# A change to a kernel

A Trainium2 kernel in raw Bass for eight cores. Each change is traced through the code before it is run; then its result is given, and at the end why.

## The inputs

From the reference program:

~~~python
D_MODEL = 1024
BATCH = 16
SEQ = 2048
DEPTH = 2
HEAD_DIM_A = 64
N_HEADS_A = 6
D_A = N_HEADS_A * HEAD_DIM_A
HEAD_DIM_B = 96
N_HEADS_B = 4
D_B = N_HEADS_B * HEAD_DIM_B
POOL_WINDOWS = (2, 4, 8, 16)
N_GROUPS_C = len(POOL_WINDOWS)
GROUP_DIM_C = 64
D_C = N_GROUPS_C * GROUP_DIM_C
D_MIX = D_A + D_B + D_C
D_IN = 2 * D_A + 2 * D_B + D_C
CONV_WIDTH = 31
CHUNK = 128
D_FF = ((8 * D_MODEL // 3 + 255) // 256) * 256
RMS_EPS = 1e-6
LN_EPS = 1e-5
kernel_name = "hybrid_conv_gmlp_pool_block"
def setup_inputs(seed: int = 0) -> dict:
    key = jax.random.key(seed)
    ks = jax.random.split(key, 20)
    n = lambda k, shape, s: jax.random.normal(k, shape, jnp.float32) * s
    L = DEPTH
    return {
        "x": n(ks[0], (BATCH, SEQ, D_MODEL), 1.0),
        "norm1_g": 1.0 + n(ks[1], (L, D_MODEL), 0.02),
        "w_in": n(ks[2], (L, D_MODEL, D_IN), D_MODEL ** -0.5),
        "conv_w": n(ks[3], (L, CONV_WIDTH, D_A), CONV_WIDTH ** -0.5),
        "conv_b": n(ks[4], (L, D_A), 0.01),
        "conv_ln_g": 1.0 + n(ks[5], (L, D_A), 0.02),
        "conv_ln_b": n(ks[6], (L, D_A), 0.01),
        "w_pw": n(ks[7], (L, D_A, D_A), D_A ** -0.5),
        "sg_ln_g": 1.0 + n(ks[8], (L, D_B), 0.02),
        "sg_ln_b": n(ks[9], (L, D_B), 0.01),
        "w_s": n(ks[10], (L, N_HEADS_B, CHUNK, CHUNK), CHUNK ** -0.5),
        "b_s": 1.0 + n(ks[11], (L, N_HEADS_B, CHUNK), 0.02),
        "w_pool": n(ks[12], (L, N_GROUPS_C, GROUP_DIM_C, GROUP_DIM_C), GROUP_DIM_C ** -0.5),
        "pool_scale": 1.0 + n(ks[13], (L, D_C), 0.02),
        "w_out": n(ks[14], (L, D_MIX, D_MODEL), D_MIX ** -0.5),
        "norm2_g": 1.0 + n(ks[15], (L, D_MODEL), 0.02),
        "w_gate_up": n(ks[16], (L, D_MODEL, 2 * D_FF), D_MODEL ** -0.5),
        "w_down": n(ks[17], (L, D_FF, D_MODEL), D_FF ** -0.5),
        "final_g": 1.0 + n(ks[18], (D_MODEL,), 0.02),
    }
~~~

## The kernel

This version passes the check below. Parts that the changes do not touch are left out, as marked.

~~~python
from collections import deque
import numpy as np
import concourse.bass as bass
import concourse.mybir as mybir
from concourse.bass_utils import run_bass_kernel_spmd
F32 = mybir.dt.float32
BF16 = mybir.dt.bfloat16
AF = mybir.ActivationFunctionType
ALU = mybir.AluOpType
D = 1024
S = 2048
NT = 512
NJ = S // NT
DA = 384
DB = 384
DC = 256
# ... lines 17 to 21 left out
NBLK = S // TB
NI = 8
NG = DA // NI
# ... lines 25 to 55 left out
class Prog:
# ... lines 57 to 61 left out
    def buf(self, *key, rng=None, grp=None):
# ... lines 63 to 74 left out
        elif rng is not None:
            assert b.rng == rng, (key, b.rng, rng)
        return b
    def add(self, engname, fn, reads=(), writes=(), dma=False, final=False):
        e = self.eng[engname]
        deps = {}
        def need(tok):
            if tok is None:
                return
            k, v = tok
            if deps.get(k, 0) < v:
                deps[k] = v
        for b in reads:
            need(b.w)
            for o in b.ov:
                need(o.w)
        for b in writes:
            need(b.w)
            for t in b.r.items():
                need(t)
            for o in b.ov:
                need(o.w)
                for t in o.r.items():
                    need(t)
        if dma:
# ... lines 100 to 104 left out
            if prev:
                need((k, prev))
# ... lines 107 to 122 left out
        e.ops.append((fn, waits, tok, dma))
        ws = set(id(b) for b in writes)
        for b in writes:
            b.w = tok
            b.r = {}
        for b in reads:
# ... lines 129 to 134 left out
    def emit(self, nc):
        keys = set()
        for e in self.eng.values():
            for fn, waits, tok, dma in e.ops:
                keys.add(tok[0])
                for k, v in waits:
                    keys.add(k)
# ... lines 142 to 145 left out
        with nc.Block() as block:
            def mk(e):
                def body(eh):
                    for fn, waits, tok, dma in e.ops:
# ... lines 150 to 152 left out
                        ins.then_inc(sems[tok[0]], 16 if dma else 1)
# ... lines 154 to 167 left out
def build_program(nseq=2, depth=2):
    nc = bass.Bass("TRN2", target_bir_lowering=False)
    P = Prog()
    L = depth
    def din(name, shape):
        return nc.dram_tensor(name, list(shape), F32, kind="ExternalInput").ap()
    x_d = din("x", [nseq, S, D])
    w_a_d = din("w_a", [L, 128, 8, 2 * DA])
    w_uv_d = din("w_uv", [L, 128, 8, 2 * DB])
    w_z_d = din("w_z", [L, 128, 8, DC])
    conv_t_d = din("conv_t", [L, 128, NG * ND * TB])
    conv_b_d = din("conv_b", [L, 32, DA])
    w_pw_d = din("w_pw", [L, 128, 3, DA])
    sg_ln_g_d = din("sg_ln_g", [L, DB])
    sg_ln_b_d = din("sg_ln_b", [L, DB])
    w_s_d = din("w_s", [L, 128, 4, 128])
    w_pool_d = din("w_pool", [L, 128, 2, 128])
    w_out_d = din("w_out", [L, 128, 8, D])
    w_gu_d = din("w_gate_up", [L, NF // 2, 128, 2, 8, 256])
    w_down_d = din("w_down", [L, 128, NF, D])
    pv_d = din("pvec", [128, L, NPV])
    final_g_d = din("final_g", [D])
    out_d = nc.dram_tensor("out", [nseq, S, D], F32, kind="ExternalOutput").ap()
    wod = [nc.dram_tensor("wod%d" % i, [128, 5, D], BF16, kind="Internal").ap() for i in range(L)]
    yd = [nc.dram_tensor("yd%d" % i, [S, DA], BF16, kind="Internal").ap() for i in range(2)]
# ... lines 193 to 215 left out
    pv = alloc("pv", [128, L, NPV], F32)
# ... lines 217 to 221 left out
    r1 = alloc("r1", [128, 16], F32)
    r2 = alloc("r2", [128, 16], F32)
# ... lines 224 to 236 left out
        def b(self, *tag, lo=0, n=None, grp=None):
            n = self.nb - lo if n is None else n
            return B(self.name, *tag, rng=(self.off + lo, self.off + lo + n), grp=grp)
# ... lines 240 to 245 left out
    woB = AT("woB", 12288, [128, 2, D], BF16)
    xb = [AT("xb%d" % j, 28672 + 8192 * j, [128, 8, NT], BF16) for j in range(NJ)]
    h2T = [AT("h2T%d" % j, 28672 + 8192 * j, [128, 8, NT], BF16) for j in range(NJ)]
    ybT = [AT("ybT%d" % j, 28672 + 8192 * j, [128, 3, NT], BF16) for j in range(NJ)]
    yc = [AT("yc%d" % j, 28672 + 8192 * j + 4096, [128, 2, NT], BF16) for j in range(NJ)]
# ... lines 251 to 258 left out
    pp = AT("pp", 94208, [128, 4, DC], BF16)
    y2 = AT("y2", 98304, [128, NBLK + 2, NG], BF16)
# ... lines 261 to 265 left out
    vconv = AT("vconv", 120000, [128, NG, ND, TB], BF16)
    ug = AT("ug", 110784, [128, 4, DB], BF16)
    vg = AT("vg", 113856, [128, 4, DB], F32)
    vn2 = [AT("vn%d" % i, (120000, 126144)[i], [128, 4, DB], BF16) for i in range(2)]
    ybt = AT("ybt", 123072, [128, 4, DB], BF16)
    sgB = AT("sgB", 129216, [128, 2, DB], F32)
    sqa = [AT("sqa%d" % i, (129216, 130240, 131264, 133056)[i], [128, NT], BF16) for i in range(4)]
    cb32 = AT("cb32", 132288, [32, DA], BF16)
    wpf = AT("wpf", 96256, [128, 2, 128], F32)
# ... lines 275 to 281 stand in the diff
    osA = [AT("osA%d" % i, o, [128, D], F32) for i, o in enumerate((114688, 118784, 122880, 86016, 90112))]
    osB = [AT("osB%d" % i, o, [128, D], F32) for i, o in enumerate((77824, 81920, 86016, 90112, 104640))]
    osF = [AT("osF%d" % i, 28672 + 4096 * i, [128, D], F32) for i in range(8)]
    quads = [nc.alloc_psum_tensor("quad%d" % i, [128, 2048], F32) for i in range(2)]
    banks = [quads[i // 4][:, 512 * (i % 4):512 * (i % 4) + 512] for i in range(8)]
    bank_rr = [0]
    def next_bank():
        for _ in range(8):
            i = bank_rr[0] % 8
# ... lines 291 to 303 left out
    def dma(q, out, in_, reads=(), writes=(), final=False):
        return P.add(q, lambda e, out=out, in_=in_: e.dma_start(out=out, in_=in_), reads=reads, writes=writes,
                     dma=True, final=final)
    def mm(out, pairs, reads, writes, first=True, last=True):
# ... lines 308 to 313 left out
        return P.add("tensor", fn, reads=reads, writes=writes)
    def mms(groups, reads, writes):
# ... lines 316 to 322 left out
        return P.add("tensor", fn, reads=reads, writes=writes)
    def transposes(items, reads, writes):
# ... lines 325 to 329 left out
        return P.add("tensor", fn, reads=reads, writes=writes)
    def act_op(out, in_, func, reads, writes, scale=None, bias=None):
        def fn(e, out=out, in_=in_, func=func, scale=scale, bias=bias):
            kw = {}
            if scale is not None:
                kw["scale"] = scale
            if bias is not None:
                kw["bias"] = bias
            return e.activation(out=out, in_=in_, func=func, **kw)
        return P.add("scalar", fn, reads=reads, writes=writes)
    def vec(fn, reads, writes):
        return P.add("vector", fn, reads=reads, writes=writes)
    def pool(fn, reads, writes):
        return P.add("gpsimd", fn, reads=reads, writes=writes)
    def tt(out, in0, in1, op, reads, writes, eng="vector"):
        return P.add(eng, lambda e, out=out, in0=in0, in1=in1, op=op: e.tensor_tensor(out=out, in0=in0, in1=in1, op=op),
                     reads=reads, writes=writes)
    def ts(out, in0, s1, s2, op0, op1, reads, writes, eng="vector"):
# ... lines 348 to 351 left out
        return P.add(eng, fn, reads=reads, writes=writes)
    def stt(out, in0, scalar, in1, op0, op1, reads, writes):
        return vec(lambda e, out=out, in0=in0, scalar=scalar, in1=in1, op0=op0, op1=op1:
                   e.scalar_tensor_tensor(out=out, in0=in0, scalar=scalar, in1=in1, op0=op0, op1=op1),
                   reads=reads, writes=writes)
    bg = deque()
    lo = deque()
    nq = deque()
    hq = deque()
    done = set()
    def push(fn, tag=None, q=None):
        (bg if q is None else q).append((fn, tag))
    def pop(q):
        fn, tag = q.popleft()
        fn()
        if tag is not None:
            done.add(tag)
    pace = [0, 1, 1]
    def tick(n=1):
        for _ in range(n):
            if bg:
                pop(bg)
        pace[0] += 1
        if lo and pace[0] % pace[2] < pace[1]:
            pop(lo)
    def need(tag):
        while tag not in done:
            pop(bg)
    def need_lo(tag):
        while tag not in done:
            pop(lo)
    def pop_h():
        fn, tag, cond = hq[0]
        if cond is not None and cond not in done:
            return False
        hq.popleft()
        fn()
        if tag is not None:
            done.add(tag)
        return True
    def need_h(tag):
# ... lines 393 to 404 stand in the diff
        while lo:
            pop(lo)
    bC = B("consts")
    bPV = B("pv")
    def pvc(l, i):
        return pv[:, l, i:i + 1]
    def bxT(k, j):
        return B("xT", k, j)
    def bxb(j, k):
# ... lines 414 to 418 left out
    def x_dma(s, j, eng="sync"):
        for q in range(4):
            tb = 4 * j + q
            xs = xstage[min(s, 1)][j][q]
            dma(eng, xs[:], x_d[s, tb * 128:(tb + 1) * 128, :], [], [xs.b()])
    def load_w_a(l):
        dma("gpsimd", w_a[:, :, DA:2 * DA], w_a_d[l, :, :, DA:2 * DA], [], [w_a.b(1, grp="w_a")])
        dma("gpsimd", w_a[:, :, 0:DA], w_a_d[l, :, :, 0:DA], [], [w_a.b(0, grp="w_a")])
    def load_w_rest(s, l):
        dma("gpsimd", w_uv[:, :, DB:2 * DB], w_uv_d[l, :, :, DB:2 * DB], [], [w_uv.b(1, grp="w_uv")])
        dma("gpsimd", w_uv[:, :, 0:DB], w_uv_d[l, :, :, 0:DB], [], [w_uv.b(0, grp="w_uv")])
        dma("gpsimd", w_z[:], w_z_d[l], [], [w_z.b()])
        if s == 0:
            dma("gpsimd", w_pw[:], w_pw_d[l], [], [B("w_pw")])
        dma("gpsimd", wsT[:], w_s_d[l], [], [B("wsT")])
# ... lines 434 to 436 left out
    def load_conv(l):
        dma("gpsimd", vconv[:].rearrange("p g d t -> p (g d t)"), conv_t_d[l], [], [vconv.b()])
    def wo_b(i, h):
        if i == 3:
            return woB.b()
        return woA.b(i, h, lo=(0, 6144, 10240)[i], n=(6144, 4096, 2048)[i], grp="wo%d" % i)
    def load_wo(s, l):
        ha = [wo_b(0, 0), wo_b(0, 1)]
        hc = [wo_b(1, 0), wo_b(1, 1)]
        if s == 0:
            dma("gpsimd", woA[:, 0:3, :], w_out_d[l, :, 0:3, :], [], ha)
            dma("sync", wpf[:], w_pool_d[l], [], [wpf.b()])
            dma("gpsimd", woA[:, 3:5, :], w_out_d[l, :, 3:5, :], [], hc)
        else:
            dma("sync", woA[:, 0:3, :], wod[l][:, 0:3, :], [B("wod", l, 0)], ha)
            dma("sync", woA[:, 3:5, :], wod[l][:, 3:5, :], [B("wod", l, 1)], hc)
        dma("gpsimd", woA[:, 5, :], w_out_d[l, :, 5, :], [], [wo_b(2, 0)])
    def fuse_a(h):
        hs = slice(512 * h, 512 * h + 512)
        got = []
        for ci in range(3):
            bk, bb = next_bank()
            mm(bk[:], [(w_pw[:, mk, ci * 128:(ci + 1) * 128], woA[:, mk, hs]) for mk in range(3)],
               [B("w_pw"), wo_b(0, h)], [bb])
            got.append((bk, bb))
        for ci, (bk, bb) in enumerate(got):
            act_op(woA[:, ci, hs], bk[:], AF.Copy, [bb], [wo_b(0, h)])
    def fuse_c(l, h):
        hs = slice(512 * h, 512 * h + 512)
        if h == 0:
            for m in range(2):
                ts(wpl[:, m, :], wpf[:, m, :], pvc(l, PV_PS + m), None, ALU.mult, None, [wpf.b(), bPV], [B("wpl")])
        got = []
        for m in range(2):
            bk, bb = next_bank()
            mm(bk[:], [(wpl[:, m, :], woA[:, 3 + m, hs])], [B("wpl"), wo_b(1, h)], [bb])
            got.append((bk, bb))
        for m, (bk, bb) in enumerate(got):
            act_op(woA[:, 3 + m, hs], bk[:], AF.Copy, [bb], [wo_b(1, h)])
    def keep_wo(l):
        dma("sync", wod[l][:, 0:3, :], woA[:, 0:3, :], [wo_b(0, 0), wo_b(0, 1)], [B("wod", l, 0)])
        dma("sync", wod[l][:, 3:5, :], woA[:, 3:5, :], [wo_b(1, 0), wo_b(1, 1)], [B("wod", l, 1)])
    def ring_b(slot, h):
        return ring[slot][h].b()
    def load_ring(l, fp, slot):
        for h in range(2):
            dma("gpsimd", ring[slot][h][:], w_gu_d[l, fp, :, h], [], [ring_b(slot, h)])
    def wd_t(ci):
        return wd1 if ci == len(CHUNKS) - 1 else wd0
    def load_wd(l, ci):
        f0, nf = CHUNKS[ci]
        dma("gpsimd", wd_t(ci)[:, 0:nf, :], w_down_d[l, :, f0:f0 + nf, :], [], [bwd(ci)])
    def bwd(ci):
        return wd_t(ci).b()
    x_dma(0, 0)
    pool(lambda e: e.memset(identF[:], 1.0), [], [bC])
    pool(lambda e: e.affine_select(out=identF[:], in_=identF[:], pattern=[[-1, 128]], compare_op=ALU.is_equal,
                                   fill=0.0, base=0, channel_multiplier=1), [bC], [bC])
    pool(lambda e: e.tensor_copy(out=identb[:], in_=identF[:]), [bC], [bC])
    pool(lambda e: e.memset(onesb[:], 1.0), [], [bC])
    pool(lambda e: e.memset(mhalf[:], -0.5), [], [bC])
# ... lines 498 to 505 stand in the diff
                                   fill=0.0, base=0, channel_multiplier=1), [bC2], [bC2])
    pool(lambda e: e.affine_select(out=M8[:], in_=M8[:], pattern=[[TB, NI]], compare_op=ALU.is_ge,
# ... lines 508 to 513 stand in the diff
                              allow_small_or_imprecise_dtypes=True), [], [B("bw")])
        T = dF[:, 0, :]
        for g, w in enumerate((2, 4, 8, 16)):
            pool(lambda e, w=w: e.memset(T, 1.0 / w), [], [bC3])
            pool(lambda e: e.affine_select(out=T, in_=T, pattern=[[1, 128]], compare_op=ALU.is_ge, fill=0.0,
                                           base=0, channel_multiplier=-1), [bC3], [bC3])
            pool(lambda e, w=w: e.affine_select(out=T, in_=T, pattern=[[-1, 128]], compare_op=ALU.is_ge, fill=0.0,
                                                base=w - 1, channel_multiplier=1), [bC3], [bC3])
            tt(band[:, g, :], T, identF[:], ALU.subtract, [bC, bC3], [bC3], eng="gpsimd")
            pool(lambda e, w=w, g=g: e.memset(bandp[:, g, :], 1.0 / w), [], [bC3])
# ... lines 524 to 527 left out
    def band_vec():
        bb_ = B("bw")
        for g, w in enumerate((2, 4, 8, 16)):
            ts(bw[:, g, :], bw[:, g, :], float(w), None, ALU.min, None, [bb_], [bb_])
        vec(lambda e: e.reciprocal(out=bw, in_=bw), [bb_], [bb_])
        for g, w in enumerate((2, 4, 8, 16)):
            ts(bw[:, g, :], bw[:, g, :], 1.0 / w, None, ALU.subtract, None, [bb_], [bb_])
        pool(lambda e: e.affine_select(out=bw, in_=bw, pattern=[[0, 4], [1, 32]], compare_op=ALU.is_ge, fill=0.0,
                                       base=0, channel_multiplier=-1), [bb_], [bb_])
    def band_fin():
        bb_ = B("bw")
# ... lines 539 to 545 stand in the diff
        def sq(k):
            i = sq_rr[0] % len(sqa)
            sq_rr[0] += 1
            sqs[k] = i
            act_op(sqa[i][:], xT[:, k, jc(j)], AF.Square, [bxT(k, j)], [sqa[i].b()])
        def add(p):
            a, b = sqs[2 * p], sqs[2 * p + 1]
            tt(sqr[p % 2][:], sqa[a][:], sqa[b][:], ALU.add, [sqa[a].b(), sqa[b].b()], [B("sqr", p % 2)])
        def stat(p):
            if p == 0:
                st["bk"], st["bb"] = next_bank()
            bk, bb = st["bk"], st["bb"]
            def fn(e, bk=bk, p=p):
                ins = None
                for q in range(4):
                    ins = e.matmul(bk[:, q:q + 1], sqr[p % 2][:, q * 128:(q + 1) * 128], ocS[:, 0:1],
                                   start=(p == 0 and q == 0), stop=(p == 3), skip_group_check=True)
# ... lines 563 to 569 stand in the diff
                       scale=pvc(l, PV_G1 + k))
        def fin():
# ... lines 572 to 591 stand in the diff
            bk, bb = next_bank()
            transposes([(bk[:, q * 128:(q + 1) * 128], xs[q][:, k * 128:(k + 1) * 128], identF[:])
                        for q in range(4)], [xs[q].b() for q in range(4)] + [bC], [bb])
            if k % 2 == 0:
                act_op(xT[:, k, jc(j)], bk[:], AF.Copy, [bb], [bxT(k, j)])
            else:
                vec(lambda e, bk=bk, k=k: e.tensor_copy(out=xT[:, k, jc(j)], in_=bk[:]), [bb], [bxT(k, j)])
        for k in range(8):
            push(lambda k=k: f(k))
    def fin_store(s, j, stages):
        br = B("r", "rF", j)
        def f(q, hf):
# ... lines 604 to 612 left out
            if hf == 1:
                dma("sync", out_d[s, tb * 128:(tb + 1) * 128, :], os_[:],
                    [os_.b(0, lo=0, n=2048), os_.b(1, lo=2048, n=2048)], [], final=True)
        for q in range(4):
            for hf in range(2):
                push(lambda q=q, hf=hf: f(q, hf))
    def pre(s, j):
        if s > 0:
            fin_store(s - 1, j, osA if j < 2 else osB)
# ... lines 622 to 628 stand in the diff
        return y2.b(u, i, lo=(2 + 32 * u) * NG * 2, n=32 * NG * 2, grp="y2")
    def toep_b(b, i):
        return toep.b(b, i, lo=3072 * b, n=3072, grp="toep")
    def xc_b(b):
        return [xc.b(b, 0, lo=0, n=12288, grp="xc"), xc.b(b, 1, lo=61440, n=12288, grp="xc")]
    xcv = xc[:, :, 0:3072].rearrange("p h (t c) -> p h t c", c=DA)
    def xct(t):
        return xcv[:, t // 8, t % 8, :]
    def A(s, l, j, n=1):
        need(("r1", s, l, j))
        yt = ytok[j % 2]
        for q in range(4):
            tc_ = slice(q * 128, (q + 1) * 128)
            rc = r1[:, 4 * j + q:4 * j + q + 1]
            br = B("r", "r1", j)
            rd = [bxb(j, k) for k in range(8)]
            bk, bb = next_bank()
            mm(bk[:, 0:DA], [(xb[j][:, k, tc_], w_a[:, k, DA:2 * DA]) for k in range(8)],
               rd + [w_a.b(1, grp="w_a")], [bb])
            sg = sig[q % 2]
            act_op(sg[:], bk[:, 0:DA], AF.Sigmoid, [bb, br], [sg.b()], scale=rc)
            tick(n)
            tick(n)
            bk, bb = next_bank()
            mm(bk[:, 0:DA], [(xb[j][:, k, tc_], w_a[:, k, 0:DA]) for k in range(8)],
               rd + [w_a.b(0, grp="w_a")], [bb])
            stt(yt[:, q, :], bk[:, 0:DA], rc, sg[:], ALU.mult, ALU.mult, [bb, br, sg.b()],
                [yt.b(q, lo=768 * q, n=768)])
            tick(n)
            tick(n)
        ydt = yd[s % 2]
        byd = B("yd", s % 2, j)
        dma("sync", ydt[j * NT:(j + 1) * NT, :].rearrange("(q p) c -> p q c", p=128), yt[:],
            [yt.b(q, lo=768 * q, n=768) for q in range(4)], [byd])
        src = ydt.rearrange("(b t) (i g) -> i t b g", t=TB, i=NI)
# ... lines 664 to 674 stand in the diff
                    if i % 2 == 0:
                        ts(o, v, M8[:, i:i + 1], None, ALU.mult, None, [vconv.b(), bC2], wr)
                    else:
                        act_op(o, v, AF.Copy, [vconv.b(), bC2], wr, scale=M8[:, i:i + 1])
                push(f, None, lo)
    def cb_load(l):
        dma("sync", cbf[:], conv_b_d[l], [], [cbf.b()])
    def cb_closures(l):
        bf, br_, bm, bo = cbf.b(), cbr.b(), cbm.b(), cb32.b()
        def f0():
            vec(lambda e: e.tensor_copy(out=cbm[:], in_=cbf[:]), [bf], [bm])
            ts(cb32[:], cbm[:], identF[0:32, 0:1], None, ALU.mult, None, [bm, bC], [bo])
            tt(cbr[:], cbf[:], cbm[:], ALU.subtract, [bf, bm], [br_])
        def f1():
            vec(lambda e: e.tensor_copy(out=cbm[:], in_=cbr[:]), [br_], [bm])
            stt(cb32[:], cbm[:], identF[0:32, 1:2], cb32[:], ALU.mult, ALU.add, [bm, bC, bo], [bo])
            tt(cbr[:], cbr[:], cbm[:], ALU.subtract, [br_, bm], [br_])
        def f2():
            vec(lambda e: e.tensor_copy(out=cbm[:], in_=cbr[:]), [br_], [bm])
            stt(cb32[:], cbm[:], identF[0:32, 2:3], cb32[:], ALU.mult, ALU.add, [bm, bC, bo], [bo])
        push(f0, None, lo)
        push(f1, None, lo)
        push(f2, None, lo)
    def conv(mid):
        def ev(bk, bb, b):
            act_op(xcv[:, :, :, 32 * b:32 * b + 32], bk[:].rearrange("p (c h t) -> p h t c", h=2, t=8), AF.Copy,
                   [bb], xc_b(b))
        held = []
        for b in range(12):
            bk, bb = next_bank()
            def fn(e, bk=bk, b=b):
# ... lines 706 to 708 left out
                for gp in range(4):
                    g = 4 * b + gp
                    for d in range(ND):
                        ins = e.matmul(bk[:, gp * 128:(gp + 1) * 128], y2[:, 2 - d:2 - d + NBLK, g],
# ... lines 713 to 715 left out
            P.add("tensor", fn, reads=[y2b(-1, 0)] + [y2b(u, i) for u in range(NJ) for i in range(NI)] +
                  [toep_b(b, i) for i in range(NI)] + [cb32.b(), bC], writes=[bb])
# ... lines 718 to 722 left out
            tick(2)
            if b == 5:
                mid()
    def lna_closures(s, l):
        bst = [B("bna", i) for i in range(4)]
        allx = [x for b in range(12) for x in xc_b(b)]
        def stats(t):
            ti = t % 4
            vec(lambda e: e.bn_stats(out=bna[:, ti, 0:6], in_=xct(t)), allx, [bst[ti]])
            vec(lambda e: e.bn_aggr(out=bna[:, ti, 8:10], in_=bna[:, ti, 0:6]), [bst[ti]], [bst[ti]])
        def fin():
            ts(bna[:, :, 10], bna[:, :, 9], LN_EPS, None, ALU.add, None, bst, bst)
# ... lines 735 to 737 left out
        def app(t):
            ti = t % 4
            if ti == 3:
                act_op(xct(t), xct(t), AF.Identity, [bst[ti]] + allx, [B("xh", t)],
# ... lines 742 to 745 left out
        for tq in range(4):
            for ti in range(4):
                push(lambda t=4 * tq + ti: stats(t), None, lo)
            push(fin, None, lo)
            for ti in range(4):
                push(lambda t=4 * tq + ti: app(t), ("lna", s, l, tq) if ti == 3 else None, lo)
    def lnt(s, l, ct):
        need_lo(("lna", s, l, 3))
        allx = [x for b in range(12) for x in xc_b(b)]
        qk, qb = next_quad()
        for tq in range(4):
            transposes([(qk[:, (4 * tq + ti) * 128:(4 * tq + ti + 1) * 128],
                         xct(4 * tq + ti)[:, ct * 128:(ct + 1) * 128], identF[:]) for ti in range(4)],
                       [B("xh", 4 * tq + ti) for ti in range(4)] + allx + [bC], [qb[tq]])
        for j in range(NJ):
            act_op(silT[:, ct, j * NT:(j + 1) * NT].rearrange("p (b t) -> p b t", t=TB),
                   qk[:].rearrange("p (t b) -> p b t", t=TB)[:, 32 * j:32 * j + 32, :], AF.Silu, qb + [bPV],
                   [silT.b(ct, j, lo=4096 * ct + 1024 * j, n=1024)], scale=pvc(l, PV_LNG + ct), bias=pvc(l, PV_LNB + ct))
            tick()
    def V(s, l, j, qs=range(4)):
        def vstat(q):
            bst = B("bnv")
            vec(lambda e: e.bn_stats(out=bnv[:, q * 6:q * 6 + 6], in_=vg[:, q, :]),
                [vg.b(q, lo=1536 * q, n=1536)], [bst])
            vec(lambda e: e.bn_aggr(out=bnv[:, 24 + 2 * q:26 + 2 * q], in_=bnv[:, q * 6:q * 6 + 6]), [bst], [bst])
        rd = [bxb(j, k) for k in range(8)] + [w_uv.b(1, grp="w_uv")]
        br = B("r", "r1", j)
        for q in qs:
            bk, bb = next_bank()
            mm(bk[:, 0:DB], [(xb[j][:, k, q * 128:(q + 1) * 128], w_uv[:, k, DB:2 * DB]) for k in range(8)], rd, [bb])
            act_op(vg[:, q, :], bk[:, 0:DB], AF.Gelu, [bb, br], [vg.b(q, lo=1536 * q, n=1536)],
                   scale=r1[:, 4 * j + q:4 * j + q + 1])
            tick(2)
            push(lambda q=q: vstat(q))
            tick(1)
# ... lines 781 to 784 left out
        def pw():
            mvv = bnv[:, 24:32].rearrange("p (q t) -> p q t", t=2)
            ts(bnv[:, 32:36], mvv[:, :, 1], LN_EPS, None, ALU.add, None, [bst], [bst])
# ... lines 788 to 792 left out
        def ap2(q):
            stt(vn[:, q, :], vg[:, q, :], bnv[:, 32 + q:33 + q], sgB[:, 1, :], ALU.mult, ALU.add,
                [vg.b(q, lo=1536 * q, n=1536), bst, sgB.b(1, grp="sgB")], [vn.b(q, lo=768 * q, n=768)])
        push(pw)
        for q in range(4):
            push(lambda q=q: ap1(q))
        for q in range(4):
            push(lambda q=q: ap2(q), ("vn", s, l, j) if q == 3 else None)
    def U(s, l, j, qs=range(4)):
        rd = [bxb(j, k) for k in range(8)] + [w_uv.b(0, grp="w_uv")]
        br = B("r", "r1", j)
        for q in qs:
            bk, bb = next_bank()
            mm(bk[:, 0:DB], [(xb[j][:, k, q * 128:(q + 1) * 128], w_uv[:, k, 0:DB]) for k in range(8)], rd, [bb])
            act_op(ug[:, q, :], bk[:, 0:DB], AF.Gelu, [bb, br], [ug.b(q, lo=768 * q, n=768)],
                   scale=r1[:, 4 * j + q:4 * j + q + 1])
            tick(3)
    def SP(s, l, j):
        need(("vn", s, l, j))
        vn = vn2[j % 2]
        for h in range(4):
            hc = slice(96 * h, 96 * h + 96)
            bk, bb = next_bank()
            mm(bk[:, 0:DB].rearrange("p (q d) -> p q d", q=4), [(wsT[:, h, :], vn[:, :, hc])],
# ... lines 817 to 822 stand in the diff
            bv = bk.bitcast(BF16)
# ... lines 824 to 831 stand in the diff
    def Z(s, l, j):
        i = j % 2
        br = B("r", "r1", j)
        rd = [bxb(j, k) for k in range(8)] + [w_z.b()]
        for q in range(4):
            rc = r1[:, 4 * j + q:4 * j + q + 1]
            bk, bb = next_bank()
            mm(bk[:, 0:DC], [(xb[j][:, k, q * 128:(q + 1) * 128], w_z[:, k, :]) for k in range(8)], rd, [bb])
            act_op(zh[i][:, q, :], bk[:, 0:DC], AF.Copy, [bb, br], [zb(zh, i, q)], scale=rc)
            stt(zl[i][:, q, :], bk[:, 0:DC], rc, zh[i][:, q, :], ALU.mult, ALU.subtract, [bb, br, zb(zh, i, q)],
                [zb(zl, i, q)])
            tick(2)
    def ZB(s, l, j):
        i = j % 2
        for h in range(2):
# ... lines 847 to 858 left out
                                (o[0:32, 0, :], bandp[:, g, :], zl[1 - i][:, 3, gc])]
                    else:
                        seq += [(o[0:32, 0, :], bandc[:, 0, g, :], zh[i][:, 0, gc]),
                                (o[0:32, 0, :], bandc[:, 1, g, :], zh[i][:, 0, gc]),
                                (o[0:32, 0, :], bandc[:, 0, g, :], zl[i][:, 0, gc])]
                    for n, (out, l_, r_) in enumerate(seq):
                        ins = e.matmul(out, l_, r_, start=(n == 0), stop=(n == len(seq) - 1), skip_group_check=True)
                return ins
            rd = [zb(z, i, q) for z in (zh, zl) for q in range(4)]
# ... lines 868 to 882 stand in the diff
        for n in range(8):
            nc_ = slice(n * 128, (n + 1) * 128)
            bk, bb = next_bank()
            pairs = [(woA[:, 5, nc_], ybT[j][:, 0, :])] + [(woB[:, i, nc_], ybT[j][:, 1 + i, :]) for i in range(2)]
            pairs += [(woA[:, 3 + i, nc_], yc[j][:, i, :]) for i in range(2)]
            pairs += [(woA[:, i, nc_], silT[:, i, jt]) for i in range(3)]
            mm(bk[:], pairs, [silT.b(i, j, lo=4096 * i + 1024 * j, n=1024) for i in range(3)] +
               [ybT[j].b(), yc[j].b(), wo_b(2, 0), wo_b(3, 0), wo_b(0, n // 4), wo_b(1, n // 4)], [bb])
            tt(xT[:, n, jc(j)], xT[:, n, jc(j)], bk[:], ALU.add, [bxT(n, j), bb], [bxT(n, j)])
            tick_n(2)
    def norm2(s, l, j):
        norm_closures(s, l, j, r2, "r2", False)
        hold = {}
        br = B("r", "r2", j)
        def dia():
            for q in range(4):
                act_op(dF[:, q, :], identF[:], AF.Copy, [br, bC, bC3], [B("dF", q)], scale=r2[:, 4 * j + q:4 * j + q + 1])
# ... lines 900 to 907 left out
        hq.append((dia, None, ("r2", s, l, j)))
# ... lines 909 to 914 left out
    def FFN(s, l, after):
        cnt = [0]
        for ci, (f0, nf) in enumerate(CHUNKS):
            last = ci + 1 == len(CHUNKS)
            if ci == 0:
                order = [(fi, j) for j in range(NJ) for fi in range(2)]
                order += [(fi, j) for fi in range(2, nf) for j in range(NJ)]
            else:
                order = [(fi, j) for fi in range(nf) for j in range(NJ)]
            for oi, (fi, j) in enumerate(order):
                f = f0 + fi
                fp, half = f // 2, f % 2
                slot = fp % NRING
                fc = slice(half * 128, half * 128 + 128)
                need_h(("h2", s, l, j))
# ... lines 930 to 943 stand in the diff
                    after()
            order = [(n, j) for j in range(NJ) for n in range(8)] if last else \
                    [(n, j) for n in range(8) for j in range(NJ)]
            for n, j in order:
                bk, bb = next_bank()
                mm(bk[:], [(wd_t(ci)[:, fi, n * 128:(n + 1) * 128], act[:, fi, jc(j)]) for fi in range(nf)],
                   [act_b(fi, j) for fi in range(nf)] + [bwd(ci)], [bb])
                tt(xT[:, n, jc(j)], xT[:, n, jc(j)], bk[:], ALU.add, [bxT(n, j), bb], [bxT(n, j)])
                if last:
                    if n == 7:
                        if l + 1 < L:
                            norm_closures(s, l + 1, j, r1, "r1", True)
                        else:
                            norm_closures(s, l, j, rF, "rF", False)
                            if s + 1 == nseq:
# ... lines 959 to 968 stand in the diff
                        x_dma(s + 1, 0)
                        x_dma(s + 1, 1)
            if ci + 1 < len(CHUNKS):
                load_wd(l, ci + 1)
    for s in range(nseq):
        for l in range(L):
            if l == 0:
                if s == 0:
                    pre(0, 0)
                    need(("r1", 0, 0, 0))
                    band_pool()
                    pre(0, 1)
                    A(s, l, 0)
                    band_vec()
                    pre(0, 2)
                    A(s, l, 1)
                    band_fin()
                    need(("r1", 0, 0, 2))
# ... lines 987 to 1005 stand in the diff
                A(s, l, 0)
                toep_closures()
                cb_closures(l)
                A(s, l, 1)
                A(s, l, 2)
            dma("sync", sgB[:, 0, :], sg_ln_g_d[l].partition_broadcast(128), [], [sgB.b(0, grp="sgB")])
            dma("sync", sgB[:, 1, :], sg_ln_b_d[l].partition_broadcast(128), [], [sgB.b(1, grp="sgB")])
            pool(lambda e: e.memset(y2[:, 0:2, :], 0.0), [], [y2b(-1, 0)])
            A(s, l, 3)
            drain()
            mask_ws()
            V(s, l, 0)
            U(s, l, 0)
            conv(lambda s=s, l=l: V(s, l, 1))
            load_wo(s, l)
            lna_closures(s, l)
            pace[1], pace[2] = 2, 3
# ... lines 1023 to 1028 stand in the diff
                    V(s, l, j + 2)
# ... lines 1030 to 1050 stand in the diff
                WO(s, l, j)
                norm2(s, l, j)
            nxt = None
            if l + 1 < L:
                nxt = l + 1
            elif s + 1 < nseq:
                nxt = 0
            def after(s=s, l=l, nxt=nxt):
                load_wd(l, 0)
                if nxt is not None:
                    load_w_a(nxt)
                    load_w_rest(s if nxt else s + 1, nxt)
            FFN(s, l, after)
    drain()
    assert not bg and not lo and not nq and not hq
# ... lines 1066 to 1129 left out
~~~

## The check

Each version is built for the chip and then run in the instruction-level simulator with its race detector on. The run must end, and the outputs must be finite and agree with the reference within bounds. A version can fail by a data race, a semaphore race, a deadlock, NaN or inf, wrong values, a read of memory that it has not written, or a refusal by the build. The simulator fills memory that was never written with NaN and refuses most reads of bytes that still belong to an earlier tile.

## Change 1, to the kernel above

~~~diff
--- before.py
+++ after.py
@@ -275,7 +275,7 @@
     cbf = AT("cbf", 124608, [32, DA], F32)
     cbr = AT("cbr", 126144, [32, DA], F32)
     cbm = AT("cbm", 127680, [32, DA], BF16)
-    XSO = [[45056, 61440, 77824, 12288], [45056, 61440, 45056, 61440]]
+    XSO = [[45056, 61440, 77824, 61440], [45056, 61440, 45056, 61440]]
     xstage = [[[AT("xst%d_%d_%d" % (h, j, q), XSO[h][j] + 4096 * q, [128, D], F32) for q in range(4)]
                for j in range(NJ)] for h in range(min(2, nseq))]
     gFB = AT("gFB", 94208, [128, D], F32)
@@ -393,12 +393,15 @@
         while tag not in done:
             if not hq or not pop_h():
                 pop(nq)
-    def tick_n(n):
+    tn = [0]
+    def tick_n(n, m=3):
+        tn[0] += 1
+        for _ in range(m // 2 + (m % 2) * (tn[0] % 2)):
+            if nq:
+                pop(nq)
         for _ in range(n):
             if not hq or not pop_h():
                 break
-        if nq:
-            pop(nq)
     def drain():
         while bg:
             pop(bg)
@@ -498,8 +501,8 @@
     pool(lambda e: e.memset(ocS[:], 1.0 / 1024.0), [], [bC])
     load_w_a(0)
     dma("sync", pv[:], pv_d, [], [bPV])
-    for j0 in range(1, NJ):
-        x_dma(0, j0)
+    x_dma(0, 1, "gpsimd")
+    x_dma(0, 2, "gpsimd")
     bC2 = B("consts2")
     pool(lambda e: e.memset(M8[:], 1.0), [], [bC2])
     pool(lambda e: e.affine_select(out=M8[:], in_=M8[:], pattern=[[-TB, NI]], compare_op=ALU.is_ge,
@@ -508,6 +511,7 @@
                                    fill=0.0, base=TB - 1, channel_multiplier=-1), [bC2], [bC2])
     bC3 = B("consts3")
     load_conv(0)
+    load_w_rest(0, 0)
     bw = dF[:, 1, :].rearrange("p (g t) -> p g t", g=4)
     def band_pool():
         pool(lambda e: e.iota(bw, [[0, 4], [1, 32]], base=1, channel_multiplier=0,
@@ -539,7 +543,7 @@
         vec(lambda e: e.tensor_copy(out=bandc[:, 0], in_=bw), [bb_], [bC3])
         tt(bandc[:, 1], bw, bandc[:, 0], ALU.subtract, [bb_, bC3], [bC3])
     sq_rr = [0]
-    def norm_closures(s, l, j, rt, kind, with_xb):
+    def norm_closures(s, l, j, rt, kind, with_xb, xbv=False):
         st = {}
         sqs = {}
         br = B("r", kind, j)
@@ -563,7 +567,7 @@
                 return ins
             P.add("tensor", fn, reads=[B("sqr", p % 2), bC], writes=[bb])
         def mkxb(k):
-            if k % 2 == 0:
+            if xbv or k % 2 == 0:
                 ts(xb[j][:, k, :], xT[:, k, jc(j)], pvc(l, PV_G1 + k), None, ALU.mult, None, [bxT(k, j), bPV], [bxb(j, k)])
             else:
                 act_op(xb[j][:, k, :], xT[:, k, jc(j)], AF.Copy, [bxT(k, j), bPV], [bxb(j, k)],
@@ -572,20 +576,19 @@
             ts(rt[:, 4 * j:4 * j + 4], st["bk"][:, 0:4], RMS_EPS, None, ALU.add, None, [st["bb"]], [br])
             pool(lambda e: e.tensor_tensor(out=rt[:, 4 * j:4 * j + 4], in0=rt[:, 4 * j:4 * j + 4],
                                            in1=mhalf[:, 0:4], op=ALU.pow), [br, bC], [br])
-        def step(p):
-            if p >= 2:
-                stat(p - 2)
-            if p < 4:
-                for k in (2 * p, 2 * p + 1):
-                    if with_xb:
-                        mkxb(k)
-                    sq(k)
-            if 1 <= p <= 4:
-                add(p - 1)
-            if p == 5:
+        def step(i):
+            if i >= 5 and i % 2 == 1:
+                stat((i - 5) // 2)
+            if i < 8:
+                if with_xb:
+                    mkxb(i)
+                sq(i)
+            if i >= 3 and i % 2 == 1 and i <= 9:
+                add((i - 3) // 2)
+            if i == 11:
                 fin()
-        for p in range(6):
-            push(lambda p=p: step(p), (kind, s, l, j) if p == 5 else None, nq if kind == "r2" else None)
+        for i in range(12):
+            push(lambda i=i: step(i), (kind, s, l, j) if i == 11 else None, nq if kind == "r2" else None)
     def x_tr(s, j):
         xs = xstage[min(s, 1)][j]
         def f(k):
@@ -622,7 +625,11 @@
         x_tr(s, j)
         if s > 0 and j < 2:
             push(lambda: x_dma(s, j + 2))
-        norm_closures(s, 0, j, r1, "r1", True)
+        if s == 0 and j == 1:
+            push(lambda: x_dma(0, 3))
+        if j == 3:
+            push(lambda: None, ("x3", s))
+        norm_closures(s, 0, j, r1, "r1", True, s == 0 or j >= 2)
     def y2b(u, i):
         if u < 0:
             return y2.b("h", n=2 * 2 * NG)
@@ -664,11 +671,13 @@
         for i in range(NI):
             dma("sync", y2[TB * i:TB * (i + 1), 2 + 32 * j:2 + 32 * (j + 1), :], src[i, :, 32 * j:32 * (j + 1), :],
                 [byd], [y2b(j, i)])
-    def toep_closures():
+    def toep_closures(guard=None):
         gs = NG // 3
-        for part in range(3):
+        for part in ((2, 0, 1) if guard else (0, 1, 2)):
             for i in range(NI):
                 def f(part=part, i=i):
+                    if guard and part < 2:
+                        need(guard)
                     o = toep[:, part * gs:(part + 1) * gs, :, i, :]
                     v = vconv[:, part * gs:(part + 1) * gs, :, :]
                     wr = [toep_b(b, i) for b in range(4 * part, 4 * part + 4)]
@@ -817,6 +826,11 @@
                [vn.b(q, lo=768 * q, n=768) for q in range(4)] + [B("wsT")], [bb])
             stt(ybt[:, :, hc], bk[:, 0:DB].rearrange("p (q d) -> p q d", q=4), pvc(l, PV_BS + h), ug[:, :, hc],
                 ALU.add, ALU.mult, [bb, bPV] + [ug.b(q, lo=768 * q, n=768) for q in range(4)], [ybt.b()])
+    def evict(out, in_, reads, writes, j):
+        if j + 1 < NJ:
+            act_op(out, in_, AF.Copy, reads, writes)
+        else:
+            vec(lambda e: e.tensor_copy(out=out, in_=in_), reads, writes)
     def TR(s, l, j):
         for cts in ((0, 1), (2,)):
             bk, bb = next_bank()
@@ -824,8 +838,8 @@
             transposes([(bv[:, (ct - cts[0]) * 512 + q * 128:(ct - cts[0]) * 512 + (q + 1) * 128],
                          ybt[:, q, ct * 128:(ct + 1) * 128], identb[:]) for ct in cts for q in range(4)],
                        [ybt.b(), bC], [bb])
-            act_op(ybT[j][:, cts[0]:cts[-1] + 1, :].rearrange("p c t -> p (c t)"), bv[:, 0:512 * len(cts)], AF.Copy,
-                   [bb], [ybT[j].b()])
+            evict(ybT[j][:, cts[0]:cts[-1] + 1, :].rearrange("p c t -> p (c t)"), bv[:, 0:512 * len(cts)],
+                  [bb], [ybT[j].b()], j)
             tick(1)
     def zb(tl, i, q):
         return tl[i].b(q, lo=512 * q, n=512)
@@ -868,15 +882,15 @@
             if j > 0:
                 rd += [zb(zh, 1 - i, 3), zb(zl, 1 - i, 3)]
             P.add("tensor", fn, reads=rd + [bC3], writes=[bb])
-            act_op(pp[:, :, 128 * h:128 * h + 128].rearrange("p q (g c) -> p g q c", g=2),
-                   bk[:].rearrange("p (g q c) -> p g q c", g=2, q=4), AF.Copy, [bb], [pp.b()])
+            evict(pp[:, :, 128 * h:128 * h + 128].rearrange("p q (g c) -> p g q c", g=2),
+                  bk[:].rearrange("p (g q c) -> p g q c", g=2, q=4), [bb], [pp.b()], j)
             tick(1)
     def PT(s, l, j):
         bk, bb = next_bank()
         bv = bk.bitcast(BF16)
         transposes([(bv[:, m * 512 + q * 128:m * 512 + (q + 1) * 128], pp[:, q, 128 * m:128 * m + 128], identb[:])
                     for m in range(2) for q in range(4)], [pp.b(), bC], [bb])
-        act_op(yc[j][:].rearrange("p m t -> p (m t)"), bv[:, 0:1024], AF.Copy, [bb], [yc[j].b()])
+        evict(yc[j][:].rearrange("p m t -> p (m t)"), bv[:, 0:1024], [bb], [yc[j].b()], j)
         tick(1)
     def WO(s, l, j):
         jt = slice(j * NT, (j + 1) * NT)
@@ -930,14 +944,14 @@
                 rdh = [bh2(j, k) for k in range(8)]
                 kg, bg_ = next_bank()
                 mm(kg[:], [(ring[slot][0][:, k, fc], h2T[j][:, k, :]) for k in range(8)], rdh + [ring_b(slot, 0)], [bg_])
-                tick_n(3)
+                tick_n(3, 4)
                 ku, bu = next_bank()
                 mm(ku[:], [(ring[slot][1][:, k, fc], h2T[j][:, k, :]) for k in range(8)], rdh + [ring_b(slot, 1)], [bu])
                 t = tsil[cnt[0] % 2]
                 cnt[0] += 1
                 act_op(t[:], kg[:], AF.Silu, [bg_], [t.b()])
                 tt(act[:, fi, jc(j)], t[:], ku[:], ALU.mult, [t.b(), bu], [act_b(fi, j)])
-                tick_n(3)
+                tick_n(3, 4)
                 if (oi + 1) % 8 == 0 and fp + NRING < NF // 2:
                     load_ring(l, fp + NRING, slot)
                 if ci == 0 and oi == 7:
@@ -959,10 +973,7 @@
                                 fin_store(s, j, osF)
                             elif j < 2:
                                 pre(s + 1, j)
-                    if l + 1 == L:
-                        tick(2)
-                    elif n % 2 == 1:
-                        tick(1)
+                    tick(2 if l + 1 == L else 1)
                 if last and n == 0 and j == 0 and l + 1 == L:
                     dma("sync", gFB[:], final_g_d.partition_broadcast(128), [], [gFB.b()])
                     if s + 1 < nseq:
@@ -987,19 +998,16 @@
                     pre(0, 3)
                 else:
                     pre(s, 2)
-                    pre(s, 3)
                     A(s, l, 0, 2)
                     need(("r1", s, 0, 1))
                     load_conv(0)
-                    A(s, l, 1, 2)
-                    need(("r1", s, 0, 3))
+                    pre(s, 3)
+                    A(s, l, 1)
+                    need(("r1", s, 0, 2))
                 cb_load(l)
-                toep_closures()
+                toep_closures(("x3", s))
                 cb_closures(l)
                 A(s, l, 2)
-                if s == 0:
-                    need(("r1", 0, 0, 3))
-                    load_w_rest(0, 0)
             else:
                 load_conv(l)
                 cb_load(l)
@@ -1023,6 +1031,10 @@
             for j in range(NJ):
                 if j > 0:
                     U(s, l, j)
+                    if s == 0 and j + 1 == NJ:
+                        fuse_c(l, 0)
+                        fuse_c(l, 1)
+                        keep_wo(l)
                     ZB(s, l, j - 1)
                 SP(s, l, j)
                 if j + 2 < NJ:
@@ -1030,21 +1042,17 @@
                 Z(s, l, j)
                 if s == 0 and j in (1, 2):
                     fuse_a(j - 1)
+                if j + 1 == NJ:
+                    dma("gpsimd", woB[:], w_out_d[l, :, 6:8, :], [], [wo_b(3, 0)])
+                    pace[1], pace[2] = 1, 1
+                    lnt(s, l, 0)
                 TR(s, l, j)
                 if j > 0:
                     PT(s, l, j - 1)
-            dma("gpsimd", woB[:], w_out_d[l, :, 6:8, :], [], [wo_b(3, 0)])
-            pace[1], pace[2] = 1, 1
-            lnt(s, l, 0)
+            lnt(s, l, 1)
             ZB(s, l, NJ - 1)
-            if s == 0:
-                fuse_c(l, 0)
-            lnt(s, l, 1)
+            lnt(s, l, 2)
             PT(s, l, NJ - 1)
-            if s == 0:
-                fuse_c(l, 1)
-                keep_wo(l)
-            lnt(s, l, 2)
             for fp in range(NRING):
                 load_ring(l, fp, fp)
             for j in range(NJ):
~~~

### Trace

1. Hunks in order.
 - `XSO[0][3]` goes from 12288 to 61440, the bytes of `XSO[0][1]`.
 - `tick_n` gains `m` and pops `nq` by parity.
 - `x_dma(0,1)` and `x_dma(0,2)` go to gpsimd; `x_dma(0,3)` leaves the prologue.
 - `load_w_rest(0, 0)` moves to the prologue.
 - `norm_closures` goes from 6 to 12 steps and gains `xbv`.
 - `pre` pushes `x_dma(0,3)` at j=1 and the tag `("x3", s)` at j=3.
 - `toep_closures(guard)` runs part 2 first and unguarded.
 - `evict` picks Scalar or Vector for ybT, pp and yc.
 - FFN calls `tick_n(3, 4)`; its tail uses `tick(2 if l + 1 == L else 1)`.
 - The s>0 prologue pushes `pre(s, 3)` later and needs only `r1` of block 2 before toep.
 - `fuse_c`, `keep_wo`, the woB load and `lnt(s, l, 0)` move earlier.

2. Staging for s=0. Does the 61440 alias lose block 1? In `pre(0,1)` the order in `bg` is 8 `x_tr` closures, then `x_dma(0,3)`, then 12 norm steps. The DMA is therefore added after every transpose that reads `xst0_1`. `add` walks `b.ov`, taking `o.w` and `o.r`, so the write waits for those transposes. x_tr(0,3) is pushed later, in `pre(0,3)`. The alias is ordered.

3. Early `load_w_rest(0,0)`. `w_uv` and `w_z` are declared in left-out lines. `w_a` needs 8*768*2 = 12288 bytes, and woB at 12288 with xb from 28672 suggests w_uv and w_z fill 12288 to 28672, the former home of xst0_3. With that stage moved, no printed s=0 stage lies there.

4. The 12-step norm. sq(0)..sq(7) run at i=0..7; add(0) runs at i=3 and add(3) at i=9; stat(0) at i=5 and stat(3) at i=11, followed by fin. At i=5, stat(0) reads sqr0 before add(1) writes sqr1. At i=7, stat(1) reads sqr1 before add(2) writes sqr0. sqa has 4 slots: at i=4, sq reuses slot 0 after add(0) at i=3; at i=5, slot 1 likewise. The order holds. The bank is taken at i=5 and released by fin at i=11; intervening bank users include A. `next_bank` is partly left out, so nothing more is claimed about it.

5. Toep placement. `AT("toep", ...)` is left out. Its size is fixed by `toep_b`: 12 blocks of 3072 = 36864 bytes. The printed neighbours that live with it are xb ending at 28672+32768 = 61440, y2 at 98304, ug at 110784, vg at 113856 and vconv at 120000. The gap 61440 to 98304 is exactly 36864. The guard on parts 0 and 1 also fits: these cover 61440 to 86016, where stage 3 sits. Part 2 (b = 8..11) is then 86016 to 98304.

6. What else uses 86016 to 98304 around toep time? `osA`/`osB` hold tiles at 86016 and 90112 (4096 bytes each), and `gFB` is at 94208. All three belong to `fin_store`. For s=0 there is no `fin_store`, and xst0_2 (77824 to 94208) is finished by the need of r1 block 2. So the first sequence is fine. For s=1, `pre(1,3)` begins with `fin_store(0, 3, osB)`: 8 closures, pushed ahead of x_tr. Are they all popped before part 2 starts?

7. Counting `bg` from the end of FFN(0, 1), taking it empty before the last chunk's tail. At n==7, j=0 pushes rF0 (12) and pre(1,0) (8+8+1+12 = 29), a total of 41; j=1 pushes 41; j=2 and j=3 push 12 each, so 106 in all. `tick(2)` follows each n. Pops that find work: 2 at j=0, then 16 for each of j=1..3, so 50. Remaining: 3 of rF1, pre(1,1) 29, rF2 12, rF3 12 = 56.

8. s=1, l=0. `pre(1,2)` adds 8+8+12 = 28, giving 84. `A(s, l, 0, 2)` makes 16 tick calls of 2, so 32 pops, which empty rF1 and pre(1,1). `need(("r1", 1, 0, 1))` returns. `load_conv(0)` is added after osA is finished. `pre(1,3)` adds 8+8+1+12 = 29: 52+29 = 81. `A(s, l, 1)` pops 16: rF2 and 4 of rF3. `need(("r1", 1, 0, 2))` pops 8 of rF3 and 28 of pre(1,2), and stops there. `bg` now holds the whole of pre(1,3), with `fin_store(0,3)` at its head, none popped. The margin is wide: 36 closures had to be popped by the need, so a few items of miscount change nothing.

9. `toep_closures(("x3", 1))` fills `lo` with part 2, i=0..7, first. `pace` was left at 1, 1, so every tick pops `lo`. In `A(s, l, 2)`, tick 1 runs fin_store f(0,0), then toep part 2 i=0; tick 2 runs f(0,1), then i=1; tick 8 runs f(3,1), then i=7. `if guard and part < 2` does not hold part 2 back. In the old order `need(("r1", s, 0, 3))` stood before toep and guaranteed that all this was emptied; that wait is gone.

10. Consequence on the bytes. The tracker orders these accesses by program order, so there is no race, but the order itself is wrong. Part 2 with i=0 writes 32-byte runs every 256 bytes across 86016 to 98304, so gFB gets bf16 weights, and later fin_store closures would scale by them (the read is in lines 604 to 612, left out). Those values stay finite.

11. The other direction is worse. Each later f(q, hf) writes an fp32 tile `os_` from osB. The choice of tile is left out, but four of five in rotation must include 86016 or 90112. Such a write at closure k covers toep slots i<k that have already been built, and those slots are never rebuilt. Even q=0 with hf=1 follows i=0.

12. What conv reads there: `toep` is bf16, so each surviving fp32 word is two bf16 elements. The low half is effectively arbitrary mantissa bits, with exponent 255 about once in 256, and many more near 1e38. A 4096-byte tile over 128 partitions has 131072 such halves, so hundreds of NaN or inf patterns land even in the share left by later i. `conv` for s=1, b = 8..10 multiplies them; the results enter xc, then LayerNorm and Silu, and each touched token row becomes NaN.

13. Remaining hunks. `x3` is always pushed before the guard is used, so `need` does not empty `bg`. `fuse_c` at j=3 follows `fuse_a(1)` at j=2, so `keep_wo` stores finished halves. woB is loaded after the last V, U and Z. The Trainium skill lets VectorE read PSUM at any dtype, and `evict` writes SBUF, so it is legal. ZB(3) follows PT(2), so pp is safe.

14. Weighing. The fault of steps 8 to 12 depends only on program order. Both wrong finite output of sequence 0 (gFB) and NaN through toep in sequence 1 are expected; non-finite values are the sharper result. The toep base is inferred by exact packing. Forecast: the run finishes without a race and shows NaN or inf, with wrong finite values the alternative.

Verdict before the run: it produces NaN or inf (chance of passing: 8 in 100).

### Result

The version read memory that it had not written, or went out of bounds.

~~~text
RuntimeError: Attempt to read data for sbuf tensor sqa0_118 (id: 81) accessed memory that's potentially conflicting with
  - sgB_117 (line 235, 
~~~

## Trying a fix

The printed part names a read of sqa0 (129216 to 130240) inside sgB (129216 to 132288); it is cut there. In A(s, l, 2) sixteen ticks pop pre(s, 3) only through norm step 6. The sgB loads follow, while add(2) at step 7 still reads sq(4) and sq(5). Dropping the `need` on `r1` of block 3, with the norm now split into 12 steps, set it off. That need must precede the sgB loads; A(s, l, 3) asks for it next anyway. The same drop lets toep part 2 run among fin_store(0, 3, osB), as steps 9 to 11 find, so it needs a tag behind fin_store. Likewise fin_store(0, 1, osA) is now pending at A(1, 0, 0), where osA likely overlaps ytok and sig, whose lines are left out; it had finished there before.

~~~diff
--- before.py
+++ after.py
@@ -623,4 +623,5 @@
         if s > 0:
             fin_store(s - 1, j, osA if j < 2 else osB)
+        push(lambda: None, ("fs", s, j))
         x_tr(s, j)
         if s > 0 and j < 2:
@@ -677,6 +678,6 @@
             for i in range(NI):
                 def f(part=part, i=i):
-                    if guard and part < 2:
-                        need(guard)
+                    if guard:
+                        need(guard if part < 2 else ("fs", guard[1], 3))
                     o = toep[:, part * gs:(part + 1) * gs, :, i, :]
                     v = vconv[:, part * gs:(part + 1) * gs, :, :]
@@ -999,4 +1000,5 @@
                 else:
                     pre(s, 2)
+                    need(("fs", s, 1))
                     A(s, l, 0, 2)
                     need(("r1", s, 0, 1))
@@ -1017,4 +1019,5 @@
                 A(s, l, 1)
                 A(s, l, 2)
+            need(("r1", s, l, 3))
             dma("sync", sgB[:, 0, :], sg_ln_g_d[l].partition_broadcast(128), [], [sgB.b(0, grp="sgB")])
             dma("sync", sgB[:, 1, :], sg_ln_b_d[l].partition_broadcast(128), [], [sgB.b(1, grp="sgB")])
~~~

Every square is consumed before sgB takes its bytes, and toep part 2 starts only after the last fin_store has used gFB and osB. The osA stages are finished before A of the second sequence. The added closures are empty and each tag is pushed before it is needed, so no queue runs dry. Several closures now run in one burst, but they are still popped first in, first out. The remaining risk is an overlap in the left-out layout around the moved lnt or fuse_c. Chance of passing: 77 in 100.

The patched version passed the check.

The run confirms that the patched version passes; it was not run on a chip. The `r1` wait cures the `sgB` fault and only holds the two `sgB` DMAs and the `y2` memset behind the last five norm steps, which `A(s, l, 3)` runs at its start anyway; moving the `sgB` DMAs after `A(s, l, 3)` should also do. The two `fs` waits rest on left-out lines, were not tested alone, and may add order. Two waits were dropped: by the count the fault comes first in sequence 0, where the dropped wait is `need(("r1", 0, 0, 3))`; the line `need(("r1", s, 0, 3))` stood in the branch of the second sequence, and its drop opens both the `sgB` and the `toep` case there.

## Why change 1 failed

The rule, from the code and the message: a tile's last reader must be added before an aliasing tile's writer. Before change 1 a wait on `r1` of block 3 guaranteed it for layer 0, one in the branch of the first sequence and one in that of the second, though with 6-step norms the ticks had already emptied the queue before either.

`add` in `Prog` orders the late read after the DMA through `o.w`, so there is no race; the order itself is wrong. By that program order a chip would add LayerNorm gain and bias bytes in place of squares and spoil `r1` of block 3 (not run).

The trace in hindsight. The trace rightly expected a failure, but its forecast of NaN from `toep` in sequence 1 was not right: the run stopped on `sqa0` under `sgB`. No step opened the `sgB` DMAs.

Step 4, "The order holds", goes too far: it tested `sqa` only against itself, while the `sgB` DMAs come between norm steps 6 and 7. Step 6, "the first sequence is fine", holds only for 86016 to 98304; by the same count sequence 0 already fails at 129216. Step 9 named a removed wait, but followed it only to `toep`. Step 14's "shows NaN or inf" is false. Steps 10 and 12 also let `fin_store` and `conv` read overwritten bytes as values, where the simulator refuses a read that conflicts with an aliasing tile.

Steps 5 and 9 to 12 rest on the left-out base of `toep` and the left-out choice of `os_` in `fin_store`. No run showed that fault: the patched version orders part 2 behind `fin_store`, and its pass does not show that the fault was there.

To carry over. When a change removes or moves a `need` that emptied a closure queue, or puts more closures in the queue, count the closures still pending at each later write to an aliased buffer, and check that none of them reads the old tile.
